# A change to a kernel

A Trainium2 kernel in Tile. Each change is traced through the code before it is run; then its result is given, and at the end why.

## The inputs

From the reference program:

~~~python
D_MODEL = 1024
BATCH = 1
SEQ = 256
DEPTH = 1
N_MEM = 256
HEAD_DIM = 64
N_GMLP_GROUPS = 6
N_FOX_HEADS = 6
N_MEM_HEADS = 4
D_GMLP = N_GMLP_GROUPS * HEAD_DIM
D_FOX = N_FOX_HEADS * HEAD_DIM
D_MEMQ = N_MEM_HEADS * HEAD_DIM
D_MIX = D_GMLP + D_FOX + D_MEMQ
D_IN = 2 * D_GMLP + 3 * D_FOX + N_FOX_HEADS + D_MEMQ
CHUNK = 128
Q_BLOCK = 128
D_FF = 4 * D_MODEL
RMS_EPS = 1e-6
NEG_INF = -1e30
DEPTH_2 = 2
N_MIXERS = 2
A_HEADS = 16
A_KV_HEADS = 2
A_HEAD_DIM = 64
WINDOW = 128
BLOCK = 128
NUM_BUCKETS = 32
MAX_DISTANCE = 128
B_HEADS = 16
Q_LORA = 256
KV_LORA = 128
QK_NOPE = 64
QK_ROPE = 32
V_DIM = 64
ROPE_BASE = 10000.0
D_FF_2 = 2816
EPS = 1e-6
NEG = -1e30
N_A_LAYERS = (DEPTH_2 + 1) // 2
N_B_LAYERS = DEPTH_2 // 2
A_IN_COLS = (A_HEADS + 2 * A_KV_HEADS) * A_HEAD_DIM
B_IN_COLS = Q_LORA + KV_LORA + QK_ROPE
_drawn_inputs = setup_inputs
def setup_inputs(seed=0):
    out = dict(first_inputs(seed))
    for name, value in second_inputs(seed + 1).items():
        if name != "x":
            out[name + "_2"] = value
    return out
def setup_inputs(seed=0):
    import zlib
    import numpy as np
    out = dict(_drawn_inputs(seed))
    spreads = {}
    factors = {'norm_mem': 8.0,
     'gmlp_v_norm': 3.056,
     'ffn_norm1_2': 3.314,
     'mix_norm_2': 3.024,
     'ffn_norm2_2': 3.421,
     'a_q_gain_2': 8.0,
     'a_k_gain_2': 8.0,
     'a_sinks_2': 4.31,
     'b_q_norm_2': 8.0,
     'b_kv_norm_2': 5.047,
     'b_q_gain_2': 8.0,
     'b_k_gain_2': 8.0}
    for name, (base, spread) in spreads.items():
        noise = np.random.default_rng([zlib.crc32(name.encode()), seed]).standard_normal(out[name].shape)
        drawn = base * np.exp(spread * noise) if base else spread * noise
        out[name] = __import__('jax').numpy.asarray(drawn.astype(out[name].dtype))
    for name, factor in factors.items():
        out[name] = (out[name] * factor).astype(out[name].dtype)
    return out
~~~

## The kernel

This version passes the check below. Parts that the changes do not touch are left out, as marked.

~~~python
from contextlib import ExitStack
import numpy as np
import concourse.bass as bass
import concourse.tile as tile
from concourse import mybir
from concourse._compat import with_exitstack
F32 = mybir.dt.float32
F32R = mybir.dt.float32r
BF16 = mybir.dt.bfloat16
I32 = mybir.dt.int32
AF = mybir.ActivationFunctionType
ALU = mybir.AluOpType
AX = mybir.AxisListType
P = 128
T = 256
D = 1024
KT = 8
EPS = 1e-6
NEG = -1e30
CHUNK_COLS = 2048
PART = 1024
STAGGER = 8
DN_CUT = 6
GAINS = ["norm_pre_mix", "norm_post_mix", "norm_pre_ffn", "norm_post_ffn", "norm_mem"]
GAINS2 = ["ffn_norm1_2", "mix_norm_2", "ffn_norm2_2"]
C_GV = 88
C_AQ, C_AK = 91, 92
C_BQN, C_BKVN = 93, 95
C_BQ, C_BK = 96, 97
C_THR = 98
C_BLK = 99
N_COLS = 101
# ... lines 33 to 38 stand in the diff
CW3 = float(np.float32(TWO_PI - CW1 - CW2))
MAGIC = 12582912.0
PI_LO = 3.1415925
@with_exitstack
def block_kernel(ctx: ExitStack, tc: tile.TileContext, a: dict, out: bass.AP, upto: int = 99):
    nc = tc.nc
    pool = lambda name, bufs, **kw: ctx.enter_context(tc.tile_pool(name=name, bufs=bufs, **kw))
    lead = pool("lead", 1)
    wp = pool("wp", 1)
    res = pool("res", 1)
    tp = pool("tp", 2)
    cst = pool("cst", 1)
    sm = pool("sm", 1)
    psp = pool("psp", 8, space=bass.MemoryType.PSUM)
    act, dve, gp, pe = nc.scalar, nc.vector, nc.gpsimd, nc.tensor
    def bank():
        return psp.tile([P, 512], F32, tag="ps", name="ps")
    order = []
    RAW, HL, AHEAD = 3, 6, 4
    class Stream:
        def __init__(self):
            self.nd = self.ns = self.ng = 0
            self.parts, self.hl, self.late = [], {}, None
        def total(self):
            return sum(len(c) for _, c in order)
        def dma(self):
            if self.nd >= len(order):
                return
            ap, cuts = order[self.nd]
            t = wp.tile([P, CHUNK_COLS], F32, tag="raw", bufs=RAW, name=f"raw{self.nd}")
# ... lines 69 to 72 left out
        def split(self, eng=dve):
            i = self.ns
            while len(self.parts) <= i and self.nd < len(order):
                self.dma()
            if i >= len(self.parts):
                return False
            t, n, last = self.parts[i]
            h = wp.tile([P, PART + STAGGER], F32R, tag=f"wh{i % HL}", name=f"wh{i}")
            lo = wp.tile([P, PART + STAGGER], F32R, tag=f"wl{i % HL}", name=f"wl{i}")
            act.copy(h[:, :n], t)
            self.hl[i] = (h, lo)
            self.ns += 1
            self.low(eng)
            self.late = (lo[:, :n], t, h[:, :n], last)
            return True
        def low(self, eng=dve):
            if self.late:
                lo, t, h, last = self.late
                eng.tensor_tensor(out=lo, in0=t, in1=h.bitcast(F32), op=ALU.subtract)
                if last:
                    self.dma()
            self.late = None
        def get(self, ahead=None):
            i = self.ng
            while self.ns < i + 1 + (AHEAD if ahead is None else ahead) and self.split():
                pass
            if self.ns <= i + 2 or self.ns == self.total():
# ... lines 100 to 108 stand in the diff
        for j, k in enumerate(kts):
            c = off + k * n
            s0, s1 = first and j == 0, last and j == len(kts) - 1
            pe.matmul(ps, lhsT=h[:, c:c + m], rhs=x[0][k], start=s0, stop=False)
            pe.matmul(ps, lhsT=h[:, c:c + m], rhs=x[1][k], start=False, stop=False)
            pe.matmul(ps, lhsT=lo[:, c:c + m], rhs=x[0][k], start=False, stop=s1)
    def mm_n(ps, w, off, n, x, tt, kts, first, last):
        h, lo = w
        ts = slice(tt * P, tt * P + P)
        for j, (k, kk) in enumerate(kts):
            c = off + kk * n
            s0, s1 = first and j == 0, last and j == len(kts) - 1
# ... lines 121 to 126 stand in the diff
    xl = [res.tile([P, T], F32R, name=f"xl{k}") for k in range(KT)]
    X = (xh, xl)
    lead.tile([P, 32], F32, name="fill")
    mhalf = lead.tile([P, 32], F32, name="mhalf")
    rbd = lead.tile([P, 3, 64], BF16, name="rbd")
    relb = lead.tile([P, 2, 16], F32, name="relb")
# ... lines 133 to 138 left out
    cols = cst.tile([P, N_COLS], F32, name="cols")
    rows = cst.tile([P, N_ROWS], F32, name="rows")
    posn = cst.tile([P, 2], I32, name="posn")
    gp.memset(mhalf, -0.5)
    ident = kon[:, K_ID:K_ID + P]
# ... lines 144 to 146 left out
    def gcol(i, k):
        return cols[:, i * KT + k:i * KT + k + 1]
    def g2(name, layer):
        return len(GAINS) + 2 * GAINS2.index(name) + layer
    def rstd_pow(dst, src, n):
        gp.tensor_tensor(out=dst, in0=src, in1=mhalf[:, :n], op=ALU.pow)
    def new_acc(tag="acc"):
        return tp.tile([P, T], F32, tag=tag, bufs=2 if tag == "acc" else 1, name=tag)
    def add_sq(acc, k, src):
        if k == 0:
            act.activation(out=acc, in_=src, func=AF.Square)
        else:
            sq = tp.tile([P, T], F32, tag="sq", name="sq")
            act.activation(out=sq, in_=src, func=AF.Square)
            gp.tensor_tensor(out=acc, in0=acc, in1=sq, op=ALU.add)
    def add_sq_gp(acc, k, src):
        sq = acc if k == 0 else tp.tile([P, T], F32, tag="sq", name="sq")
        gp.tensor_tensor(out=sq, in0=src, in1=src, op=ALU.mult)
# ... lines 165 to 169 left out
    def split_plain(h, lo, src):
        act.copy(h, src)
        dve.tensor_tensor(out=lo, in0=src, in1=h.bitcast(F32), op=ALU.subtract)
    def colsum(*accs):
        ps = bank()
        for tt in range(2):
            for i, acc in enumerate(accs):
                pe.matmul(ps[:, tt:tt + 1], lhsT=acc[:, tt * P:tt * P + P], rhs=ones[:, 0:1],
                          start=i == 0, stop=i == len(accs) - 1)
        return ps
    def norm_cols(*accs):
        ps = colsum(*accs)
        ms = sm.tile([P, 2], F32, tag="ms", bufs=3, name="ms")
        dve.tensor_scalar(out=ms, in0=ps[:, 0:2], scalar1=1.0 / D, scalar2=EPS, op0=ALU.mult, op1=ALU.add)
        rs = sm.tile([P, 2], F32, tag="rs", bufs=3, name="rs")
        rstd_pow(rs, ms, 2)
        return ms, rs
    def diag(col2):
        dg = tp.tile([P, T], F32, tag="dg", bufs=1, name="dg")
        for tt in range(2):
            dve.tensor_scalar(out=dg[:, tt * P:tt * P + P], in0=ident, scalar1=col2[:, tt:tt + 1], scalar2=None, op0=ALU.mult)
        return dg
    def bcast_ps(dg):
        ps = bank()
        pe.matmul(ps[:, :T], lhsT=ones, rhs=dg, start=True, stop=True)
        return ps
    def bcast(col2, tag="rb", dg=None):
        ps = bcast_ps(dg if dg is not None else diag(col2))
        rb = tp.tile([P, T], F32, tag=tag, bufs=1, name=tag)
        act.copy(rb, ps[:, :T])
        return rb
    late = []
    def prep(k, g, acc):
        act.activation(out=xh[k], in_=x[k], func=AF.Copy, scale=gcol(g, k))
        if acc is not None:
            add_sq(acc, k, x[k])
        prep_end()
        late.append((k, gcol(g, k)))
    def prep_end():
        while late:
            k, g = late.pop()
            dve.scalar_tensor_tensor(out=xl[k], in0=x[k], scalar=g, in1=xh[k].bitcast(F32), op0=ALU.mult, op1=ALU.subtract)
    def attn_exp(u):
        w0, w1 = u["w"]
        den = sm.tile([P, 2], F32, tag="den", bufs=3, name="den")
        pr = u["pp"].tile([P, w0 + w1], F32, tag="p", name="p")
        nm, scale = u["nm"], u.get("scale")
        for i, sl in enumerate((slice(0, w0), slice(w0, w0 + w1))):
            kw = {} if scale is None else {"scale": scale[i]}
            act.activation(out=pr[:, sl], in_=u["s"][:, sl], func=AF.Exp, bias=nm[:, i:i + 1],
                           accum_out=den[:, i:i + 1], **kw)
# ... lines 221 to 238 left out
        ps = bank()
# ... lines 240 to 251 left out
        st = u["pp"].tile([P, w0 + w1], F32, tag="pt", bufs=2, name="pt")
# ... lines 253 to 260 left out
        ps = opair[0]
# ... lines 262 to 272 left out
    class Pipe:
        def __init__(self, pp, oh, ol):
            self.units, self.n, self.pp, self.oh, self.ol = [], 0, pp, oh, ol
        def add(self, u):
            u["i"] = len(self.units)
            u["pp"] = self.pp
            self.units.append(u)
# ... lines 280 to 285 left out
        def step(self):
            i = self.n
            new, tail, tr, val = self.at(i), self.at(i - 1), self.at(i - 2), self.at(i - 3)
            self.score(i)
            self.score(i + 1)
            if tr:
                attn_t(tr)
            front = new["front"](new, new["ps"]) if new else []
            back = attn_tail(tail) if tail else []
            for op in front[:2] + back[:1] + front[2:4] + back[1:2] + front[4:] + back[2:]:
                op()
            if 1 in opair:
                opair.pop(1)()
            if new:
                attn_exp(new)
            if val:
                attn_o(val, self.oh, self.ol)
            ws.low()
            self.n += 1
            if self.done() and 1 in opair:
                opair.pop(1)()
        def done(self):
            return self.n >= len(self.units) + 3
# ... lines 309 to 315 stand in the diff
            al = [fa.tile([P, T], F32R, name=f"al{j}") for j in range(22)]
            def evac(j, g, u, rb):
                t = tp.tile([P, T], F32, tag="t", name="t")
                dve.tensor_tensor(out=t, in0=g, in1=rb, op=ALU.mult)
                s = ft.tile([P, T], F32, tag="s", name="s")
                act.activation(out=s, in_=t, func=AF.Silu)
# ... lines 322 to 343 stand in the diff
                mm_t(p[:, T:], ws.get(), 0, P, X, range(KT), True, True)
                evac(j, p[:, :T], p[:, T:], rb)
                if extra:
                    extra.pop(0)()
            nacc = new_acc()
            for d in range(KT):
                p = bank()
                for k0, n in ((0, DN_CUT), (DN_CUT, 11 - DN_CUT), (11, DN_CUT), (11 + DN_CUT, 11 - DN_CUT)):
                    mm_t(p[:, :T], ws.get(), 0, P, (ah[k0:], al[k0:]), range(n), k0 == 0, k0 == 11 + DN_CUT)
                t = tp.tile([P, T], F32, tag="t", name="t")
                dve.scalar_tensor_tensor(out=t, in0=p[:, :T], scalar=0.5, in1=rb, op0=ALU.mult, op1=ALU.mult)
                dve.tensor_tensor(out=x[d], in0=x[d], in1=t, op=ALU.add)
                if gnext is None:
                    nc.sync.dma_start(out=out[:, d, :], in_=x[d])
                else:
                    prep(d, gnext, nacc)
                    prep_end()
            return nacc
    def out_proj_start(pipe, oh, ol, sets):
        ps, w, todo = [bank() for _ in range(4)], [], []
        seen = 0
        for ks in sets:
            for d in range(4):
                if not seen:
                    w.append(ws.get(max(0, HL - 2 - d)))
                mm_t(ps[d][:, :T], w[d], 0, P, (oh, ol), ks, not seen, False)
                pipe.done() or pipe.step()
            seen = 1
        while not pipe.done():
            pipe.step()
        return ps, w
    def out_proj(pipe, oh, ol, sets, evac):
        ps, w = out_proj_start(pipe, oh, ol, sets[:-1])
        warm_table(AF.Silu)
        for d in range(KT):
            if d < 4:
                p = ps[d]
                mm_t(p[:, :T], w[d], 0, P, (oh, ol), sets[-1], False, True)
                ws.split()
            else:
                p = bank()
                mm_t(p[:, :T], ws.get(), 0, P, (oh, ol), sum(sets, []), True, True)
            if d == KT - 1:
                ws.low()
            evac(d, p[:, :T])
    def out_proj_add(pipe, oh, ol, sets, gnext):
        nacc = new_acc()
        def evac(d, p):
            dve.tensor_tensor(out=x[d], in0=x[d], in1=p, op=ALU.add)
            prep(d, gnext, nacc)
            if d == KT - 1:
# ... lines 395 to 409 stand in the diff
        dve.tensor_tensor(out=dr, in0=relb[:, 0], in1=relb[:, 1], op=ALU.subtract)
        for part in range(3):
            rt = sm.tile([P, 16], BF16, tag="rt", bufs=2, name="rt")
            dve.tensor_copy(rt, dr)
            for b in range(4):
                dve.tensor_copy(rbd[32 * b:32 * b + 32, part, 16 * b:16 * b + 16], rt[32 * b:32 * b + 32])
            if part < 2:
                dve.tensor_tensor(out=dr, in0=dr, in1=rt, op=ALU.subtract)
    def t5_mask(i, ns, o1):
        qt, sb = (0, i) if i < 4 else (1, i - 4)
        m = 8 // len(ns)
        for j, n in enumerate(ns):
            g = 8 * sb + m * j
            gp.tensor_tensor(out=n, in0=posr[:, None, qt * P:qt * P + P].to_broadcast([P, m, P]),
                             in1=posc[:, g:g + m, None].to_broadcast([P, m, P]), op=ALU.subtract)
            dve.tensor_scalar(out=o1[j], in0=n, scalar1=cols[:, C_THR:C_THR + 1], scalar2=None, op0=ALU.is_ge)
    def t5_mm(o1):
        m = 8 // len(o1)
        ps = bank()
        for g in range(8):
            for part in range(3):
                pe.matmul(ps[:, 64 * g:64 * g + 64], lhsT=o1[g // m][:, g % m, :], rhs=rbd[:, part, :],
                          start=part == 0, stop=part == 2)
        return ps
    def t5_evac(i, ps):
# ... lines 435 to 461 stand in the diff
            src = [a[nm][i, 0], a[nm][i, 1]] if len(a[nm].shape) == 4 else [a[nm][i]]
            for ap in src:
                n = ap.shape[-1]
                cut = cuts.get(nm) or ([DN_CUT * P, n] if nm.startswith("dn") else list(range(PART, n + 1, PART)))
                order.append((ap, cut))
    warm_table(AF.Exp)
    hot = tp.tile([P, 512], BF16, tag="t", name="hot")
    gp.memset(hot, 0.0)
    ph = bank()
    for i in range(N_HOT):
        pe.matmul(ph, lhsT=hot[:, :P], rhs=hot, start=True, stop=True)
    nc.sync.dma_start(out=cols, in_=a["cols"])
    ws.dma()
    for k in range(4):
        nc.sync.dma_start(out=x[k], in_=a["x"][:, k, :])
    ws.dma()
    for k in range(4, KT):
        nc.sync.dma_start(out=x[k], in_=a["x"][:, k, :])
    ws.dma()
# ... lines 481 to 485 left out
    with ExitStack() as es:
        mp = es.enter_context(tc.tile_pool(name="mix", bufs=1))
        pp = es.enter_context(tc.tile_pool(name="mixp", bufs=3))
# ... lines 489 to 492 left out
        uT = [mp.tile([P, T], F32, name=f"uT{i}") for i in range(3)]
        gv = [mp.tile([P, 384], F32, name=f"gv{i}") for i in range(2)]
        fv = [mp.tile([P, 384], F32, name=f"fv{i}") for i in range(2)]
        vm = [mp.tile([P, T], F32, name=f"vm{i}") for i in range(2)]
        oh = [mp.tile([P, T], F32R, name=f"oh{k}") for k in range(KT)]
        ol = [mp.tile([P, T], F32R, name=f"ol{k}") for k in range(KT)]
        wst = mp.tile([P, 6, P], F32, name="wst")
# ... lines 500 to 506 stand in the diff
        def tile_x(dst, ahead=None):
            mm_t(dst, ws.get(ahead), 0, P, X, range(KT), True, True)
        acc = new_acc()
        pf = [bank(), bank()]
        w = ws.get(0)
        for k in range(KT):
            split_to(xh[k], xl[k], x[k], gcol(0, k))
            add_sq_gp(acc, k, x[k])
            if k in (3, 7):
                ws.split()
            if k in (3, 7):
                ws.low()
        for c in range(4):
            for tt in range(2):
                mm_n(pf[tt][:, :390], w, 0, 390, X, tt, [(2 * c, 0), (2 * c + 1, 1)], c == 0, c == 3)
            w = ws.get(min(4, c + 2))
# ... lines 523 to 525 left out
        pq = [bank() for _ in range(3)]
        mm_t(pq[0][:, :T], w, 0, P, X, range(KT), True, True)
        ms_x, rs_x = norm_cols(acc)
        tile_x(pq[0][:, T:])
        dg = diag(rs_x)
        z = sm.tile([P, 2, 6], F32, tag="z", name="z")
        for tt in range(2):
# ... lines 533 to 543 left out
        for tt in range(2):
# ... lines 545 to 548 left out
        macc = new_acc("macc")
# ... lines 550 to 554 left out
        rb = bcast(rs_x, dg=dg)
# ... lines 556 to 605 left out
        pipe = Pipe(pp, oh, ol)
# ... lines 607 to 614 left out
        for i in range(2):
# ... lines 616 to 620 left out
            else:
                _, rs_m = norm_cols(macc)
# ... lines 623 to 637 left out
        for tt in range(2):
# ... lines 639 to 641 left out
        n5 = mp.tile([P, 2, 8, P], I32, tag="ml", name="n5")
        o5 = mp.tile([P, 4, 8, P], BF16, tag="mem", name="o5")
# ... lines 644 to 649 left out
        warm_table(AF.Gelu_apprx_tanh)
        gp.tensor_tensor(out=wst, in0=wst, in1=uone[:, None, :P].to_broadcast([P, 6, P]), op=ALU.mult)
        vs = sm.tile([P, 2, 6], F32, tag="vs", name="vs")
        pu = [bank(), bank()]
        for i in range(3):
            src = pu[i // 2][:, (i % 2) * T:(i % 2) * T + T]
            tile_x(src)
            if i == 0:
                vsq = []
                for tt in range(2):
                    act.activation(out=gv[tt], in_=pg[tt][:, :384], func=AF.Gelu_apprx_tanh, scale=rs_x[:, tt:tt + 1])
                    vsq.append(pp.tile([P, 512], F32, tag="s", bufs=2, name="vsq")[:, :384])
                    act.activation(out=vsq[tt], in_=gv[tt], func=AF.Square)
            pipe.step()
            if i == 0:
                for tt in range(2):
                    dve.tensor_reduce(out=vs[:, tt], in_=vsq[tt].rearrange("p (g d) -> p g d", g=6), axis=AX.X, op=ALU.add)
                dve.tensor_scalar(out=vs, in0=vs, scalar1=1.0 / 64, scalar2=EPS, op0=ALU.mult, op1=ALU.add)
                vr = sm.tile([P, 2, 6], F32, tag="vr", name="vr")
                rstd_pow(vr.rearrange("p a b -> p (a b)"), vs.rearrange("p a b -> p (a b)"), 12)
                for tt in range(2):
                    g3 = gv[tt].rearrange("p (g d) -> p g d", g=6)
                    gp.tensor_tensor(out=g3, in0=g3, in1=vr[:, tt, :, None].to_broadcast([P, 6, 64]), op=ALU.mult)
        for i in range(3):
            src = pu[i // 2][:, (i % 2) * T:(i % 2) * T + T]
# ... lines 675 to 706 stand in the diff
    if upto == 1:
        return dump()
    with ExitStack() as es:
        fa = es.enter_context(tc.tile_pool(name="f1a", bufs=1))
        ft = es.enter_context(tc.tile_pool(name="f1t", bufs=1))
        ah = [fa.tile([P, 2, T], F32R, name=f"ah{j}") for j in range(16)]
        al = [fa.tile([P, 2, T], F32R, name=f"al{j}") for j in range(16)]
        def ev_ff(j, p):
            t = ft.tile([P, 2 * T], F32, tag="t", name="t")
            act.activation(out=t, in_=p, func=AF.Relu)
# ... lines 717 to 738 stand in the diff
            ev_ff(j, p)
            if j == 11:
                _, rs_f = norm_cols(acc)
                r2 = sm.tile([P, 2], F32, tag="r2", name="r2")
                dve.tensor_tensor(out=r2, in0=rs_f, in1=rs_f, op=ALU.mult)
# ... lines 744 to 776 stand in the diff
        bias_b.append(es.enter_context(tc.tile_pool(name="biasb", bufs=1)).tile([P, 16, T], F32, name="biasb"))
        with tc.tile_pool(name="t5", bufs=1) as tp5:
            t5 = list(enumerate(t5, 4))
# ... lines 780 to 786 stand in the diff
                    if 8 <= j < 12:
                        n = tp5.tile([P, 8, P], I32, tag="n", name="n5")
# ... lines 789 to 805 stand in the diff
        pp = es.enter_context(tc.tile_pool(name="swap", bufs=3))
        qT = [mp.tile([P, T], F32, tag="qT", bufs=4, name=f"aq{i}") for i in range(KT)]
        kn = [mp.tile([P, 2, 2, 64], F32, name=f"akn{i}") for i in range(2)]
        kT = [mp.tile([P, T], F32, name=f"akT{i}") for i in range(2)]
        va = [mp.tile([P, P], F32, name=f"av{i}") for i in range(2)]
        oh = [mp.tile([P, T], F32R, name=f"oh{k}") for k in range(KT)]
        ol = [mp.tile([P, T], F32R, name=f"ol{k}") for k in range(KT)]
        rq = mp.tile([P, KT, 2, 2], F32, name="rq")
        ga = mp.tile([P, 32], F32, name="ga")[:, 0:1]
        dve.scalar_tensor_tensor(out=ga, in0=cols[:, C_AQ:C_AQ + 1], scalar=0.125, in1=cols[:, C_AK:C_AK + 1],
                                 op0=ALU.mult, op1=ALU.mult)
        warm_table(AF.Exp)
        w, w2 = ws.get(), ws.get()
        pk = [bank(), bank()]
        for tt in range(2):
            mm_n(pk[tt][:, :T], w, 0, T, X, tt, [(j, j) for j in range(4)], True, False)
            mm_n(pk[tt][:, :T], w2, 0, T, X, tt, [(4 + j, j) for j in range(4)], False, True)
        ms_x, rs_x = norm_cols(acc)
        ex = sm.tile([P, 2], F32, tag="ex", name="ex")
        dve.tensor_scalar(out=ex, in0=ms_x, scalar1=EPS, scalar2=None, op0=ALU.mult)
        ks = sm.tile([P, 2, 2], F32, tag="ks", name="ks")
        for tt in range(2):
            sq = tp.tile([P, T], F32, tag="sq", name="sq")
            act.activation(out=sq[:, :P], in_=pk[tt][:, :P], func=AF.Square)
            dve.tensor_reduce(out=ks[:, tt], in_=sq[:, :P].rearrange("p (h d) -> p h d", h=2), axis=AX.X, op=ALU.add)
# ... lines 831 to 835 left out
        for tt in range(2):
# ... lines 837 to 853 left out
        pipe = Pipe(pp, oh, ol)
# ... lines 855 to 881 left out
            qsq[i] = tp.tile([P, T], F32, tag="sq", name="sq")
# ... lines 883 to 891 left out
        acc = out_proj_add(pipe, oh, ol, [[0, 1, 2, 3], [4, 5], [6, 7]], g2("ffn_norm2_2", 0))
# ... lines 893 to 895 left out
    acc = ffn2(acc, g2("ffn_norm1_2", 1))
# ... lines 897 to 902 left out
        for tt in range(2):
# ... lines 904 to 925 left out
    acc = ffn2(acc, g2("mix_norm_2", 1), [lambda: None] * 5 + [rope_tables])
    if upto == 6:
        return dump()
    with ExitStack() as es:
        mp = es.enter_context(tc.tile_pool(name="mla", bufs=1))
        pp = es.enter_context(tc.tile_pool(name="mlap", bufs=3))
# ... lines 932 to 939 left out
        oh = [mp.tile([P, T], F32R, name=f"oh{k}") for k in range(KT)]
        ol = [mp.tile([P, T], F32R, name=f"ol{k}") for k in range(KT)]
# ... lines 942 to 946 left out
        w, w2 = ws.get(), ws.get()
# ... lines 948 to 953 left out
        sqv = tp.tile([P, T], F32, tag="sq", name="sq")
# ... lines 955 to 959 left out
        w, wk, w2 = ws.get(), ws.get(), ws.get()
# ... lines 961 to 968 left out
        for tt in range(2):
# ... lines 970 to 972 left out
        for tt in range(2):
# ... lines 974 to 985 left out
        csq = tp.tile([P, T], F32, tag="sq", name="sq")
# ... lines 987 to 1011 left out
            s1 = sm.tile([P, 2, 8], F32, tag="s1", bufs=2, name="s1")
# ... lines 1013 to 1041 left out
        def q_rope(b, eng=dve):
# ... lines 1043 to 1065 left out
        pipe = Pipe(pp, oh, ol)
        def head(h, eng=dve):
# ... lines 1068 to 1076 left out
            pipe.add(dict(q=qt_, k=kt_, v=[vb[0][:, 64 * h:64 * h + 64], vb[1][:, 64 * h:64 * h + 64]],
                          w=(P, T), front=front_mla, o=h,
                          scale=[rqb[:, h // 4, 0, h % 4:h % 4 + 1], rqb[:, h // 4, 1, h % 4:h % 4 + 1]]))
# ... lines 1080 to 1155 left out
        acc = out_proj_add(pipe, oh, ol, [[0, 1, 2, 3], [4, 5], [6, 7]], g2("ffn_norm2_2", 1))
# ... lines 1157 to 1159 left out
def _kp(w):
    w = np.asarray(w)
    k, f = w.shape
    return w.reshape(k // P, P, f).transpose(1, 0, 2)
def _tiles(w, per):
    v = _kp(w)
    _, kt, f = v.shape
    n = f // P
    v = v.reshape(P, kt, n, P).transpose(2, 0, 1, 3).reshape(n // per, per, P, kt * P)
    return np.ascontiguousarray(v.transpose(0, 2, 1, 3).reshape(n // per, P, per * kt * P))
def _down(w):
    v = _kp(w)
    _, kt, f = v.shape
    v = v.reshape(P, 2, kt // 2, f // P, P).transpose(3, 1, 0, 2, 4)
    return np.ascontiguousarray(v.reshape(f // P, 2, P, kt // 2 * P))
def _nat(w, parts):
    v = _kp(w)
    _, kt, f = v.shape
    v = v.reshape(P, parts, kt // parts, f).transpose(1, 0, 2, 3)
    return np.ascontiguousarray(v.reshape(parts, P, kt // parts * f))
def _gate_up(g, u):
    g, u = _tiles(g, 1), _tiles(u, 1)
    return np.ascontiguousarray(np.concatenate([g, u], axis=2))
def pack(i):
# ... lines 1184 to 1186 left out
    fm = lambda t: np.ascontiguousarray(t.reshape(T, KT, P).transpose(2, 1, 0))
    o["x"] = fm(i["x"][0])
    o["mem"] = fm(i["mem"][0])
    win, wkv = i["w_in"][0], i["w_mem_kv"][0]
    o["w1q"] = _tiles(win[:, 768:1536], 1)
    o["w1f"] = _nat(win[:, 1536:1926], 4)
    o["w1k"] = _tiles(np.concatenate([win[:, 1926:2182], wkv[:, :256]], axis=1), 2)
# ... lines 1194 to 1202 stand in the diff
            o[f"gu{n}"] = _gate_up(i[f"ffn{f}_wg_2"][layer], i[f"ffn{f}_wu_2"][layer])
            o[f"dn{n}"] = _down(i[f"ffn{f}_wd_2"][layer])
            n += 1
    aw = i["a_w_in_2"][0]
    o["aq"] = _tiles(aw[:, :1024], 2)
    o["akv"] = _nat(aw[:, 1024:], 1)
    o["a_out"] = _tiles(i["a_w_out_2"][0], 2)
    bw = i["b_w_in_2"][0]
    o["bin1"] = np.ascontiguousarray(np.concatenate([_tiles(bw[:, 256:384], 1), _nat(bw[:, 384:416], 1)], axis=2))
    uq = i["b_w_uq_2"][0]
    q = [_nat(np.ascontiguousarray(uq[:, 384 * j:384 * j + 384]), 1) for j in range(4)]
    kv = i["b_w_ukv_2"][0].reshape(128, 16, 2, 64)
    kn, vn = np.ascontiguousarray(kv[:, :, 0]).reshape(1, 128, 1024), np.ascontiguousarray(kv[:, :, 1]).reshape(1, 128, 1024)
    bq = _tiles(bw[:, :256], 1)
    o["bmix"] = np.concatenate([bq[:1], kn], axis=2)
    o["bq1"] = bq[1:]
    o["uqv0"] = np.concatenate([vn[:, :, :512], q[0], q[1]], axis=2)
    o["uqv1"] = np.concatenate([q[2], vn[:, :, 512:], q[3]], axis=2)
    o["b_out"] = _tiles(i["b_w_out_2"][0], 2)
    c = np.zeros((P, N_COLS), f32)
    gains = [i[g][0] for g in GAINS] + [i[g][layer] for g in GAINS2 for layer in range(2)]
    for j, g in enumerate(gains):
        c[:, 8 * j:8 * j + 8] = g.reshape(KT, P).T
    c[:, C_GV:C_GV + 3] = i["gmlp_v_norm"][0].reshape(3, P).T
# ... lines 1227 to 1260 left out
    rb = i["rel_bias_2"]
# ... lines 1262 to 1279 left out
~~~

## The check

Each version is built for the chip and then run in the instruction-level simulator with its race detector on. The run must end, and the outputs must be finite and agree with the reference within bounds. A version can fail by a data race, a semaphore race, a deadlock, NaN or inf, wrong values, a read of memory that it has not written, or a refusal by the build. The simulator fills memory that was never written with NaN and refuses most reads of bytes that still belong to an earlier tile. Tile gives a tile its slot at its first write; tiles of one tag take their slots in the order in which the code first writes them, while other ready work may be reordered; a deadlock over slots is found when the kernel is built.

## Change 1, to the kernel above

~~~diff
--- before.py
+++ after.py
@@ -33,6 +33,7 @@
 R_FORGET, R_SINK, R_QG, R_KG, R_FREQ, N_ROWS = 0, 6, 22, 54, 86, 102
 K_ID, K_U = 0, 128
 N_HOT = 10
+MIX_ORDER = [3, 4, 5, 6, 7, 0, 1, 2]
 TWO_PI = float(2 * np.pi)
 CW1 = 6.28125
 CW2 = float(np.float32(np.round((TWO_PI - CW1) * 2**21) / 2**21))
@@ -100,9 +101,6 @@
                 self.low()
             self.ng += 1
             return self.hl.pop(i)
-        def fill(self):
-            while self.ns < self.ng + HL and self.split(gp):
-                pass
     ws = Stream()
     def mm_t(ps, w, off, n, x, kts, first, last, m=P):
         h, lo = w
@@ -121,6 +119,18 @@
             pe.matmul(ps, lhsT=x[0][k][:, ts], rhs=h[:, c:c + n], start=s0, stop=False)
             pe.matmul(ps, lhsT=x[1][k][:, ts], rhs=h[:, c:c + n], start=False, stop=False)
             pe.matmul(ps, lhsT=x[0][k][:, ts], rhs=lo[:, c:c + n], start=False, stop=s1)
+    def mm_y(banks, w, n, x, kts, first, last):
+        for tt in range(2):
+            for j in range(len(banks[tt])):
+                h, lo = w
+                ts = slice(tt * P, tt * P + P)
+                for i, k in enumerate(kts):
+                    c = (i * len(banks[tt]) + j) * n
+                    s0, s1 = first and i == 0, last and i == len(kts) - 1
+                    ps = banks[tt][j][:, :n]
+                    pe.matmul(ps, lhsT=x[0][k][:, ts], rhs=h[:, c:c + n], start=s0, stop=False)
+                    pe.matmul(ps, lhsT=x[1][k][:, ts], rhs=h[:, c:c + n], start=False, stop=False)
+                    pe.matmul(ps, lhsT=x[0][k][:, ts], rhs=lo[:, c:c + n], start=False, stop=s1)
     ctx.enter_context(tc.manual_schedule())
     x = [res.tile([P, T], F32, name=f"x{k}") for k in range(KT)]
     xh = [res.tile([P, T], F32R, name=f"xh{k}") for k in range(KT)]
@@ -309,7 +319,7 @@
     def warm_table(func):
         t = sm.tile([P, 1], F32, tag="warm", name="warm")
         act.activation(out=t, in_=mhalf[:, 0:1], func=func)
-    def ffn2(acc, gnext, extra=(), start=None, more=()):
+    def ffn2(acc, gnext, extra=(), begun=None):
         extra = list(extra)
         with tc.tile_pool(name="ffa", bufs=1) as fa, tc.tile_pool(name="fft", bufs=2) as ft:
             ah = [fa.tile([P, T], F32R, name=f"ah{j}") for j in range(22)]
@@ -322,22 +332,25 @@
                 f = tp.tile([P, T], F32, tag="f", name="f")
                 dve.tensor_tensor(out=f, in0=u, in1=s, op=ALU.mult)
                 split_plain(ah[j], al[j], f)
-            w, w2 = ws.get(), ws.get()
-            p0, p1 = bank(), bank()
-            lo7, hi = range(KT - 1), [KT - 1]
-            mm_t(p0[:, :T], w, 0, P, X, lo7, True, False)
-            mm_t(p1[:, :T], w2, 0, P, X, lo7, True, False)
-            if start:
-                start()
-            mm_t(p0[:, :T], w, 0, P, X, hi, False, True)
-            mm_t(p1[:, :T], w2, 0, P, X, hi, False, True)
-            p2 = bank()
-            mm_t(p2[:, :T], ws.get(), 0, P, X, range(KT), True, True)
-            ms, rs = norm_cols(acc, *more)
-            mm_t(p2[:, T:], ws.get(), 0, P, X, range(KT), True, True)
-            rb = bcast(rs)
-            evac(0, p0[:, :T], p1[:, :T], rb)
-            evac(1, p2[:, :T], p2[:, T:], rb)
+            if begun:
+                rb = bcast(norm_cols(acc)[1])
+                for j, p in enumerate(begun):
+                    evac(j, p[:, :T], p[:, T:], rb)
+            else:
+                w, w2 = ws.get(), ws.get()
+                p0, p1 = bank(), bank()
+                lo7, hi = range(KT - 1), [KT - 1]
+                mm_t(p0[:, :T], w, 0, P, X, lo7, True, False)
+                mm_t(p1[:, :T], w2, 0, P, X, lo7, True, False)
+                mm_t(p0[:, :T], w, 0, P, X, hi, False, True)
+                mm_t(p1[:, :T], w2, 0, P, X, hi, False, True)
+                p2 = bank()
+                mm_t(p2[:, :T], ws.get(), 0, P, X, range(KT), True, True)
+                ms, rs = norm_cols(acc)
+                mm_t(p2[:, T:], ws.get(), 0, P, X, range(KT), True, True)
+                rb = bcast(rs)
+                evac(0, p0[:, :T], p1[:, :T], rb)
+                evac(1, p2[:, :T], p2[:, T:], rb)
             for j in range(2, 22):
                 p = bank()
                 mm_t(p[:, :T], ws.get(), 0, P, X, range(KT), True, True)
@@ -395,15 +408,42 @@
                 prep_end()
         out_proj(pipe, oh, ol, sets, evac)
         return nacc
-    def y_evac(d, p, y, yacc, gi):
-        if d == KT - 1:
-            sq = tp.tile([P, T], F32, tag="sq", name="sq")
-            act.activation(out=sq, in_=p, func=AF.Square)
-        else:
-            sq = None
-            add_sq(yacc, d, p)
-        act.activation(out=y[d], in_=p, func=AF.Copy, scale=gcol(gi, d))
-        return sq
+    def y_copy(ps, y, ss, tt, h, junk):
+        act.activation(out=junk, in_=ps, func=AF.Square, accum_out=ss[:, h, tt:tt + 1])
+        dve.tensor_copy(y[tt][:, 512 * h:512 * h + 512], ps)
+    def post_scale(rs, r2=None):
+        dg = tp.tile([P, T], F32, tag="dg", bufs=1, name="dg")
+        for tt in range(2):
+            kw = dict(scalar2=None, op0=ALU.mult) if r2 is None else dict(scalar2=r2[:, tt:tt + 1], op0=ALU.mult, op1=ALU.mult)
+            dve.tensor_scalar(out=dg[:, tt * P:tt * P + P], in0=ident, scalar1=rs[:, tt:tt + 1], **kw)
+        return dg
+    class PostAdd:
+        def __init__(self, y, dg, gi, gnext, acc):
+            self.y, self.dg, self.gi, self.gnext, self.acc, self.n = y, dg, gi, gnext, acc, 0
+        def turn(self):
+            d = self.n
+            if d >= KT:
+                return
+            self.n += 1
+            ps = bank()
+            for tt in range(2):
+                pe.matmul(ps[:, tt * P:tt * P + P], lhsT=self.y[tt][:, d * P:d * P + P], rhs=self.dg[:, tt * P:tt * P + P],
+                          start=True, stop=True)
+            dve.scalar_tensor_tensor(out=x[d], in0=ps[:, :T], scalar=gcol(self.gi, d), in1=x[d], op0=ALU.mult, op1=ALU.add)
+            prep(d, self.gnext, self.acc)
+            if d == KT - 1:
+                prep_end()
+        def products(self, outs, w):
+            self.turn()
+            self.turn()
+            for k in range(KT):
+                self.turn()
+                for i, (p, wi) in enumerate(zip(outs, w)):
+                    mm_t(p, wi, 0, P, X, [k], k == 0 and i % 2 == 0, k == KT - 1 and i % 2 == 1)
+                if k == 3:
+                    ws.split()
+                if k == 4:
+                    ws.low()
     def rel_parts():
         gp.memset(rbd, 0.0)
         dr = sm.tile([P, 16], F32, tag="dr", name="dr")
@@ -435,27 +475,12 @@
         dst, o = (bias_a, 32 * i) if i < 4 else (bias_b[0], 32 * (i - 4))
         dve.tensor_tensor(out=dst[:, :, o:o + 32], in0=ps.rearrange("p (s h) -> p h s", h=16),
                           in1=smask[:, None, 32 * i:32 * i + 32].to_broadcast([P, 16, 32]), op=ALU.add)
-    def post_add(y, rb, gnext):
-        def add(d):
-            dve.tensor_tensor(out=y[d], in0=y[d], in1=rb, op=ALU.mult)
-            eng = dve if d < 2 else gp
-            eng.tensor_tensor(out=x[d], in0=x[d], in1=y[d], op=ALU.add)
-            act.activation(out=xh[d], in_=x[d], func=AF.Copy, scale=gcol(gnext, d))
-            late.append((d, gcol(gnext, d)))
-        for d in range(KT):
-            add(d)
-            if d > 1:
-                k, g = late.pop(0)
-                dve.scalar_tensor_tensor(out=xl[k], in0=x[k], scalar=g, in1=xh[k].bitcast(F32), op0=ALU.mult, op1=ALU.subtract)
-        late.reverse()
-        prep_end()
-        return new_acc()
     seq = [("w1f", 0, 4), ("w1q", 0, 6), ("w1k", 0, 2), ("w1m", 0, 1), ("w1v", 0, 2), ("w1u", 0, 3),
-           ("w_out1", 0, 4), ("ff1", 0, 16), ("ff2", 0, 8), ("gu0", 0, 22), ("dn0", 0, 8),
+           ("w_out1", 0, 4), ("ff1", 0, 16), ("ff2", 0, 16), ("gu0", 0, 22), ("dn0", 0, 8),
            ("akv", 0, 1), ("aq", 0, 4), ("a_out", 0, 4), ("gu1", 0, 22), ("dn1", 0, 8),
            ("gu2", 0, 22), ("dn2", 0, 8), ("bin1", 0, 1), ("bmix", 0, 1), ("bq1", 0, 1), ("uqv0", 0, 1), ("uqv1", 0, 1),
            ("b_out", 0, 4), ("gu3", 0, 22), ("dn3", 0, 8)]
-    cuts = {"w1f": [780], "w1v": [768, 1536], "ff2": [1024, 2048], "bin1": [1024, 1280], "uqv0": [512, 1280, 2048],
+    cuts = {"w1f": [780], "w1v": [768, 1536], "bin1": [1024, 1280], "uqv0": [512, 1280, 2048],
             "uqv1": [768, 1280, 2048]}
     for nm, i0, i1 in seq:
         for i in range(i0, i1):
@@ -500,7 +525,8 @@
         bsb = mp.tile([P, 3, P], F32, name="bsb")
         mem_ = mp.tile([P, KT, T], F32, tag="mem", name="mem")
         mem = [mem_[:, k] for k in range(KT)]
-        mh = [mp.tile([P, T], F32R, tag=f"mh{k}", name=f"mh{k}") for k in range(KT)]
+        mh_ = mp.tile([P, KT, T], F32R, tag="mh", name="mh")
+        mh = [mh_[:, k] for k in range(KT)]
         ml_ = mp.tile([P, KT, T], F32R, tag="ml", name="ml")
         ml = [ml_[:, k] for k in range(KT)]
         M = (mh, ml)
@@ -675,32 +701,49 @@
             t = pp.tile([P, 512], F32, tag="s", bufs=2, name="ut")[:, :T]
             dve.tensor_tensor(out=t, in0=src, in1=rb, op=ALU.mult)
             act.activation(out=uT[i], in_=t, func=AF.Gelu_apprx_tanh)
-        for j in range(3):
-            pm = bank()
-            for g in (2 * j, 2 * j + 1):
-                r = slice(64 * (g % 2), 64 * (g % 2) + 64)
-                for tt in range(2):
-                    pe.matmul(pm[r, tt * P:tt * P + P], lhsT=gv[tt][:, 64 * g:64 * g + 64], rhs=wst[:, g, :],
-                              start=True, stop=True)
-            t = tp.tile([P, T], F32, tag="t", name="t")
-            dve.scalar_tensor_tensor(out=t.rearrange("p (c t) -> p c t", c=2), in0=pm[:, :T].rearrange("p (c t) -> p c t", c=2),
-                                     scalar=cols[:, C_GV + j:C_GV + j + 1],
-                                     in1=bsb[:, j:j + 1, :].to_broadcast([P, 2, P]), op0=ALU.mult, op1=ALU.add)
-            f = tp.tile([P, T], F32, tag="f", name="f")
-            gp.tensor_tensor(out=f, in0=t, in1=uT[j], op=ALU.mult)
-            split_plain(oh[j], ol[j], f)
-        yacc = new_acc("macc")
-        ysq = []
-        ys = [mp.tile([P, T], F32, tag=f"mh{k}", name=f"y{k}") for k in range(KT)]
-        out_proj(pipe, oh, ol, [[3, 4, 5, 6, 7], [0, 1, 2]], lambda d, p: ysq.append(y_evac(d, p, ys, yacc, 1)))
-        t5 = [t5_mm([o5[:, 0]])]
-        _, rs_y = norm_cols(yacc, ysq[-1])
-        t5 += [t5_mm([o5[:, i]]) for i in (1, 2)]
-        dg = diag(rs_y)
-        ws.fill()
-        rb = bcast_ps(dg)[:, :T]
-        t5.append(t5_mm([o5[:, 3]]))
-        acc = post_add(ys, rb, 2)
+        def gmlp_out():
+            for j in range(3):
+                pm = bank()
+                for g in (2 * j, 2 * j + 1):
+                    r = slice(64 * (g % 2), 64 * (g % 2) + 64)
+                    for tt in range(2):
+                        pe.matmul(pm[r, tt * P:tt * P + P], lhsT=gv[tt][:, 64 * g:64 * g + 64], rhs=wst[:, g, :],
+                                  start=True, stop=True)
+                t = tp.tile([P, T], F32, tag="t", name="t")
+                dve.scalar_tensor_tensor(out=t.rearrange("p (c t) -> p c t", c=2), in0=pm[:, :T].rearrange("p (c t) -> p c t", c=2),
+                                         scalar=cols[:, C_GV + j:C_GV + j + 1],
+                                         in1=bsb[:, j:j + 1, :].to_broadcast([P, 2, P]), op0=ALU.mult, op1=ALU.add)
+                f = tp.tile([P, T], F32, tag="f", name="f")
+                gp.tensor_tensor(out=f, in0=t, in1=uT[j], op=ALU.mult)
+                split_plain(oh[j], ol[j], f)
+        while not pipe.done():
+            pipe.step()
+        y_ = mp.tile([P, 2, D], F32, tag="mh", name="y")
+        y = [y_[:, tt] for tt in range(2)]
+        ss = sm.tile([P, 2, 2], F32, tag="ss", name="ss")
+        py = [[bank() for _ in range(2)] for _ in range(2)]
+        for i, k in enumerate(MIX_ORDER):
+            if i == 5:
+                gmlp_out()
+                warm_table(AF.Silu)
+            mm_y(py, ws.get(), 512, (oh, ol), [k], i == 0, i == KT - 1)
+        ws.low()
+        for tt in range(2):
+            for h in range(2):
+                junk = pp.tile([P, 512], F32, tag="s", bufs=2, name="junk")
+                y_copy(py[tt][h], y, ss, tt, h, junk)
+        t5 = [t5_mm([o5[:, i]]) for i in range(2)]
+        ms = sm.tile([P, 2], F32, tag="ms", bufs=3, name="ms")
+        dve.tensor_tensor(out=ms, in0=ss[:, 0], in1=ss[:, 1], op=ALU.add)
+        dve.tensor_scalar(out=ms, in0=ms, scalar1=1.0 / D, scalar2=EPS, op0=ALU.mult, op1=ALU.add)
+        rs_y = sm.tile([P, 2], F32, tag="rs", bufs=3, name="rs")
+        rstd_pow(rs_y, ms, 2)
+        t5 += [t5_mm([o5[:, i]]) for i in (2, 3)]
+        dg = post_scale(rs_y)
+        acc = new_acc()
+        w = [ws.get(HL - 2 - i) for i in range(4)]
+        p = [bank() for _ in range(2)]
+        PostAdd(y, dg, 1, 2, acc).products([b[:, o:o + T] for b in p for o in (0, T)], w)
     def dump():
         for d in range(KT):
             nc.sync.dma_start(out=out[:, d, :], in_=x[d])
@@ -717,22 +760,11 @@
             f = ft.tile([P, 2 * T], F32, tag="f", name="f")
             dve.tensor_tensor(out=f, in0=t, in1=t, op=ALU.mult)
             split_plain(ah[j].rearrange("p a t -> p (a t)"), al[j].rearrange("p a t -> p (a t)"), f)
-        w = [ws.get(), ws.get()]
-        p = [bank(), bank()]
-        for k in range(KT):
-            for i in range(2):
-                mm_t(p[i][:, :T], w[i], 0, P, X, [k], k == 0, k == KT - 1)
-        for i in range(2):
-            t = ft.tile([P, 2 * T], F32, tag="t", name="t")
-            act.activation(out=t[:, :T], in_=p[i][:, :T], func=AF.Relu)
-            f = ft.tile([P, 2 * T], F32, tag="f", name="f")
-            dve.tensor_tensor(out=f[:, :T], in0=t[:, :T], in1=t[:, :T], op=ALU.mult)
-            split_plain(ah[0][:, i], al[0][:, i], f[:, :T])
-        for j in range(1, 16):
-            if j < 5:
-                t5_evac(j - 1, t5[j - 1])
-            if 2 <= j < 2 + KT:
-                add_sq(acc, j - 2, x[j - 2])
+        for j in range(2):
+            ev_ff(j, p[j])
+        for j in range(2, 16):
+            if j < 6:
+                t5_evac(j - 2, t5[j - 2])
             p = bank()
             mm_t(p[:, :T], ws.get(), 0, P, X, range(KT), True, True)
             mm_t(p[:, T:], ws.get(), 0, P, X, range(KT), True, True)
@@ -744,33 +776,37 @@
         AH = [ah[j // 2][:, j % 2] for j in range(32)]
         AL = [al[j // 2][:, j % 2] for j in range(32)]
         n5 = [ft.tile([P, 4, P], I32, tag=g, name="n5") for g in "tf"]
-        ys = [ft.tile([P, T], F32, name=f"y{k}") for k in range(KT)]
+        y = [ft.tile([P, D], F32, name=f"y{tt}") for tt in range(2)]
         half = lambda pl, **kw: pl.tile([P, 4, P], BF16, name="o5", **kw)
         o5 = [[half(ft, tag=f"o5{i}{j}") for j in range(2)] for i in range(2)] + [[half(tp, tag=g) for j in range(2)] for g in "tf"]
-        yacc = new_acc("macc")
-        for d in range(KT):
-            if d < 4:
-                t5_mask(4 + d, n5, o5[d])
-            p = bank()
-            for k0 in range(0, 32, 8):
-                mm_t(p[:, :T], ws.get(), 0, P, (AH[k0:], AL[k0:]), range(8), k0 == 0, k0 == 24)
-            ysq = y_evac(d, p[:, :T], ys, yacc, 3)
-        ws.low()
-        t5 = [t5_mm(o5[0])]
-        ps = colsum(yacc, ysq)
-        t5 += [t5_mm(o5[i]) for i in (1, 2)]
-        r4 = sm.tile([P, 2], F32, tag="r4", name="r4")
-        dve.scalar_tensor_tensor(out=r4, in0=r2, scalar=1.0 / D, in1=r2, op0=ALU.mult, op1=ALU.mult)
-        dve.tensor_tensor(out=r4, in0=r4, in1=ps[:, 0:2], op=ALU.mult)
-        dve.tensor_scalar(out=r4, in0=r4, scalar1=EPS, scalar2=None, op0=ALU.add)
+        ss = sm.tile([P, 2, 2], F32, tag="ss", name="ss")
+        m = sm.tile([P, 2], F32, tag="r4", name="r4")
         fy = sm.tile([P, 2], F32, tag="fy", name="fy")
-        rstd_pow(fy, r4, 2)
-        dve.tensor_tensor(out=fy, in0=fy, in1=r2, op=ALU.mult)
-        dg = diag(fy)
-        ws.fill()
-        rb = bcast_ps(dg)[:, :T]
-        t5.append(t5_mm(o5[3]))
-        acc = post_add(ys, rb, g2("ffn_norm1_2", 0))
+        c2 = sm.tile([P, 2], F32, tag="c2", name="c2")
+        dve.tensor_scalar(out=c2, in0=r2, scalar1=1.0 / D, scalar2=None, op0=ALU.mult)
+        dve.tensor_tensor(out=c2, in0=c2, in1=r2, op=ALU.mult)
+        for h in range(2):
+            py = [[bank()], [bank()]]
+            for i in range(16):
+                if h == 0 and i % 4 == 0:
+                    t5_mask(4 + i // 4, n5, o5[i // 4])
+                mm_y(py, ws.get(), 512, (AH, AL), [2 * i, 2 * i + 1], i == 0, i == 15)
+            if h:
+                ws.low()
+            for tt in range(2):
+                junk = ft.tile([P, 2 * T], F32, tag="tf"[tt], name="junk")
+                y_copy(py[tt][0], y, ss, tt, h, junk)
+        t5 = [t5_mm(o5[i]) for i in range(2)]
+        dve.tensor_tensor(out=m, in0=ss[:, 0], in1=ss[:, 1], op=ALU.add)
+        dve.tensor_tensor(out=m, in0=m, in1=c2, op=ALU.mult)
+        dve.tensor_scalar(out=m, in0=m, scalar1=EPS, scalar2=None, op0=ALU.add)
+        rstd_pow(fy, m, 2)
+        t5 += [t5_mm(o5[i]) for i in (2, 3)]
+        dg = post_scale(fy, r2)
+        acc = new_acc()
+        w = [ws.get(HL - 2 - i) for i in range(4)]
+        p = [bank() for _ in range(2)]
+        PostAdd(y, dg, 3, g2("ffn_norm1_2", 0), acc).products([b[:, o:o + T] for b in p for o in (0, T)], w)
     if upto == 2:
         return dump()
     with ExitStack() as es:
@@ -780,7 +816,7 @@
             o5 = {}
             def t5_step(j):
                 def f():
-                    if t5 and j > 8:
+                    if t5:
                         t5_evac(*t5.pop(0))
                     if j - 1 in o5:
                         t5.append((j - 1, t5_mm([o5.pop(j - 1)])))
@@ -789,17 +825,7 @@
                         o5[j] = tp5.tile([P, 8, P], BF16, tag="o5", bufs=2, name="o5")
                         t5_mask(j, [n], [o5[j]])
                 return f
-            acc2 = new_acc("macc")
-            def start():
-                for _ in range(2):
-                    t5_evac(*t5.pop(0))
-                sq = [acc, tp5.tile([P, T], F32, name="sq1"), tp5.tile([P, T], F32, name="sq2"), tp5.tile([P, T], F32, name="sq3"),
-                      acc2] + [tp5.tile([P, T], F32, name=f"sq{k}") for k in range(5, KT)]
-                for k in (0, 4, 1, 5, 2, 6, 3, 7):
-                    act.activation(out=sq[k], in_=x[k], func=AF.Square)
-                    if k % 4:
-                        (gp if k < 4 else dve).tensor_tensor(out=sq[k // 4 * 4], in0=sq[k // 4 * 4], in1=sq[k], op=ALU.add)
-            acc = ffn2(acc, g2("mix_norm_2", 0), [t5_step(j) for j in range(8, 16)], start, [acc2])
+            acc = ffn2(acc, g2("mix_norm_2", 0), [t5_step(j) for j in range(4, 16)], p)
         if upto == 3:
             return dump()
         mp = es.enter_context(tc.tile_pool(name="swa", bufs=1))
@@ -1194,9 +1220,10 @@
     o["w1m"] = _nat(wkv[:, 256:512], 1)
     o["w1v"] = _nat(win[:, 384:768], 2)
     o["w1u"] = _tiles(win[:, 0:384], 1)
-    o["w_out1"] = _tiles(i["w_out"][0], 2)
+    o["w_out1"] = np.ascontiguousarray(_kp(i["w_out"][0])[:, MIX_ORDER].reshape(P, 4, 2 * D).transpose(1, 0, 2))
     o["ff1"] = _tiles(i["w_ff1"][0], 2)
-    o["ff2"] = _down(i["w_ff2"][0])
+    v = _kp(i["w_ff2"][0]).reshape(P, 8, 4, 2, 512).transpose(3, 1, 0, 2, 4)
+    o["ff2"] = np.ascontiguousarray(v.reshape(16, P, 2048))
     n = 0
     for layer in range(2):
         for f in (1, 2):
~~~

### Trace

**Step 1. Hunks in order.**
- `MIX_ORDER`: a host and kernel constant, a permutation of 0..7.
- `Stream.fill` is removed.
- `mm_y` is added: token-major products, with `banks[tt][j]` holding 512 columns.
- `ffn2`: `start` and `more` go; `begun` brings two finished banks.
- `y_evac` is removed. `y_copy`, `post_scale` and `PostAdd` are added (tag `dg`, PSUM tag `ps`, `x`, `xh`, `xl`, `acc`).
- `post_add` is removed; `ff2` goes from 8 to 16 in `seq` and loses its cut entry.
- `mh`: eight tags become one `[P, KT, T]` tile, tag `mh`.
- Mix end: `gmlp_out`, the pipe drain, `y_` on tag `mh`, `ss`, four `py` banks, four `t5` banks, `PostAdd`.
- ff1 start: `ev_ff(j, p[j])` for two j; `t5_evac` moves to j = 2..5.
- ff2: `y` as two `[P, D]` tiles, junk on tags `t` and `f`, `c2`, `PostAdd`.
- `t5_step`: loses `j > 8`; its range is now 4..15.
- `pack`: new layouts for `w_out1` and `ff2`.

**Step 2. Does the `w_out1` layout match `mm_y`?** `_kp` gives [128, 8, 1024]. Permuted and reshaped to (128, 4, 2048), then transposed, it is (4, 128, 2048). Each 1024-column part is one k with all 1024 outputs. In the kernel, `mm_y(py, ws.get(), 512, (oh, ol), [k], ...)` takes c = 0 for j=0 and 512 for j=1. Trip 0 uses k=3, trip 4 k=7, trip 5 k=0, trip 7 k=2, the packed order. Eight gets meet eight parts.

**Step 3. Does `ff2` match?** (P, 8, 4, 2, 512) transposed by (3,1,0,2,4) is (2, 8, P, 4, 512): half h, group of four k, 512 outputs per k. It has three dims, so `src = [a[nm][i]]` applies, 16 times. The default cut is `range(1024, 2049, 1024)`, giving 32 parts of two k each. The loop does 2 × 16 gets with kts `[2i, 2i+1]` and c = 0, 512. For h=1, i=15 that is part 31, k = 30 and 31.

**Step 4. Weight slots.** `wh{i % 6}` has one slot per residue. Let i0 be the first part of `w = [ws.get(HL - 2 - i) for i in range(4)]`. The last `mm_y` get left ns = i0+4. The four calls use ahead 4, 3, 2, 1, each bounding ns at i0+5, so only part i0+4 is split, into the slot of i0-2, whose matmuls are already emitted. At k == 3, `ws.split()` writes i0+5 into the slot of i0-1, the last `mm_y` part, also emitted. Six tiles are then live, and i0+6 comes only at the next `ws.get()`, after all `products`. No copy waits on a later matmul.

Could a `lo` be read before it is written? At the fourth get, i+2 = i0+5, so `if self.ns <= i + 2` runs `low()`. Part i0+5 gets its `lo` by `ws.low()` at k == 4. Written in time.

**Step 5. Part counts downstream.** ff1: 32 parts, taken as 4 plus 14 × 2. gu0: 44 parts, 4 plus 20 × 2. `_gate_up` puts gate then up in each chunk, so `w` is gate0, up0, gate1, up1, and the outs `p0[:, :T]`, `p0[:, T:]`, `p1[:, :T]`, `p1[:, T:]` match `evac(j, p[:, :T], p[:, T:], rb)`.

**Step 6. Accumulation in `products`.** Two groups share one bank and interleave over k. At k=0, i=0 starts and clears the whole bank's written bits. At i=1, `k == 0 and i % 2 == 0` is false, so its first matmul finds clear bits in columns 256..511 and overwrites. From k=1 on, both add. This is the idiom the Trainium skill's PSUM page allows: first_mm only on the first matmul in the bank, with disjoint columns. Even i never gets stop, and that page states last_mm has no observable effect on hardware. Values come out right.

In `PostAdd.turn` two starts hit one bank, but each is a complete single product; clearing bits leaves the data.

**Step 7. Is `xl[k]` ready for k?** `prep` runs `prep_end()` for the previous column, then appends its own. Two turns precede the loop, so `xl[0]` is written in turn 1. At k=0, turn 2 writes `xl[1]`. At k=5, turn 7 writes `xl[6]`, and `if d == KT - 1: prep_end()` writes `xl[7]`. At k=6 and 7 `turn` returns. Every operand is produced before its matmul.

**Step 8. PSUM slots.** Mix end: four `py`, plus up to three `pm` inside `gmlp_out`, then up to four `t5` beside `py`: eight at most. After `y_copy`, four `t5`, two `p` and rotating `turn` banks: two slots remain for the rotation, each freed by the DVE read. At ffn2 entry: four `t5` + two `begun` + the column sum + the broadcast is eight, and `t5` is not needed for those to drain. Does free reuse hold, rather than strict rotation? The language's scheduler allocates from a free pool, so long-lived banks do not block the rest. No cycle.

**Step 9. ACT and DVE on one bank.** `y_copy` has `act.activation(... in_=ps ...)` and `dve.tensor_copy(..., ps)`, reads by two engines. The Trainium skill's PSUM page says even read against read collides. Tile's bank tracker serializes any same-bank pair of two engines within a tensor, so they are ordered.

**Step 10. Tags.** `mh_` and `y_` are both 8 KiB, the old total. `mh` readers are the memory products; the lines writing and reading `mh` are left out, but the sibling `ml_` has the same slice form and its tag is already handed to `n5`. `y_` waits for release. In ff2, junk on ft `t`/`f` follows `n5`'s last read at h=0, i=12. `o5[2]`, `o5[3]` hold both tp slots of `t` and `f`; nothing takes tp `t`/`f` until ffn2, after `t5_mm`. `dg` has one buffer, and ffn2's `diag` follows the last `turn`. New `sm` tiles are a few bytes.

**Step 11. Arithmetic.** `ss[:, h, tt]` summed over h gives per-token sums. Mix: rs = (ss/D + EPS)^-0.5, and out[feature, token] = y·rs, times `gcol(1, d)`, added to `x`. ff: c2 = r2²/D, m = ss·c2 + EPS, the diagonal is fy·r2; the same as the removed `r4` path. `scalar_tensor_tensor` has one PSUM input. `pow` on GpSimd touches only SBUF. `accum_out` into fresh `ss` matches `den`.

**Step 12. Norm sums and masks.** The removed `add_sq(acc, j - 2, ...)` is replaced by `prep(d, self.gnext, self.acc)`; `acc` is complete before `norm_cols(acc)` at j=11 and in `begun`. `t5_step`: j=4..7 evacuate indices 4..7; j=8 makes mask 8; j=9 multiplies 8; j=10 evacuates 8; j=13 evacuates 11. Twelve callbacks fit in twenty trips.

**Step 13. Order of `oh`.** The pipe is drained before k=3, and `gmlp_out` writes `oh[0..2]` at i == 5, before k=0. Callers of removed names in left-out lines cannot be seen; all printed uses are gone.

**Step 14. Weighing.** No fault was found. The riskiest new access is the interleaved pair of groups per bank in `products`, closed by `k == 0 and i % 2 == 0` with i=0 issued first. The forecast is a pass, with residual risk in unseen lines.

Verdict before the run: it passes the check (chance of passing: 86 in 100).

### Result

The version passed the check.

## Why change 1 passed

A near version deadlocked:

~~~text
DeadlockException: Deadlock detected!
Tile wh37_1627 (needed by I-1629, InstTensorCopy from kernel.py::83) is waiting for a slot of tag 'wh1' of pool 'wp' (bufs=1); all of that tag's slots are held by wh31_1393.
Tile raw28_1863 (needed by I-1864, InstDMACopy from kernel.py::70) is waiting for a slot of tag 'raw' of pool 'wp' (bufs=3); all of that tag's slots are held by raw25_1466, raw26_1497, raw27_1631.
If the tiles on a line above must be live at the same time, raise bufs= for their tag or give some of them another tag.
  line 1298, in kernel: with tile.TileContext(nc) as tc:
~~~

From that version to this one:

~~~diff
--- before.py
+++ after.py
@@ -439,6 +439,10 @@
             for k in range(KT):
                 self.turn()
-                for p, wi in zip(outs, w):
-                    mm_t(p, wi, 0, P, X, [k], k == 0, k == KT - 1)
+                for i, (p, wi) in enumerate(zip(outs, w)):
+                    mm_t(p, wi, 0, P, X, [k], k == 0 and i % 2 == 0, k == KT - 1 and i % 2 == 1)
+                if k == 3:
+                    ws.split()
+                if k == 4:
+                    ws.low()
     def rel_parts():
         gp.memset(rbd, 0.0)
@@ -738,5 +742,5 @@
         dg = post_scale(rs_y)
         acc = new_acc()
-        w = [ws.get() for _ in range(4)]
+        w = [ws.get(HL - 2 - i) for i in range(4)]
         p = [bank() for _ in range(2)]
         PostAdd(y, dg, 1, 2, acc).products([b[:, o:o + T] for b in p for o in (0, T)], w)
@@ -801,5 +805,5 @@
         dg = post_scale(fy, r2)
         acc = new_acc()
-        w = [ws.get() for _ in range(4)]
+        w = [ws.get(HL - 2 - i) for i in range(4)]
         p = [bank() for _ in range(2)]
         PostAdd(y, dg, 3, g2("ffn_norm1_2", 0), acc).products([b[:, o:o + T] for b in p for o in (0, T)], w)
~~~

The weak place is the four weight parts that stay live through `products`. Slot `wh{i % HL}` holds one tile per residue, six in all, and the low tiles likewise.

By the cuts, the first part of `ff1` is 31. In the near version the four `ws.get()` calls used `AHEAD` 4, so the fourth asked for splits until ns = 34 + 1 + 4 = 39, up to part 38. Part 37 shares residue 1 with part 31, and part 31 is only read by matmuls that come later in `products`. So `act.copy(h[:, :n], t)` for part 37 waits on them, while those matmuls need `xh`, written by ACT work that `prep` emits after that copy. The message names exactly this: `wh37_1627` waits for `wh1`, held by `wh31_1393`. The raw line likely follows, since the held raw tiles wait on those splits.

`ws.get(HL - 2 - i)` bounds all four calls at ns = 36. Part 36 is split only at `if k == 3`, into part 30's slot, whose matmuls are already emitted; `ws.low()` at k == 4 finishes it. Part 37 is first split after `products`.

The near version also started all four outs at k == 0, two per bank, so on a chip the second start would clear the first's bits and lose its k = 0 term: not run. The new `i % 2` tests prevent that.

On a chip. No chip run of this version is shown, and a pass in the simulator leaves that open.

The trace in hindsight. The forecast was right. Step 4 decided it: with i0 = 31 it bounds ns at 36, puts part 35 in part 29's slot and part 36 in part 30's, and leaves part 37 for after `products`, which is exactly the near version's deadlock avoided. Step 6 closed the other changed lines, the shared-bank starts. The pass settles the doubts on left-out lines in the simulator: the `mh` readers in step 10 and the callers of removed names in step 13. Step 8 rested on a free pool, and the pass fits that.

To carry over. When a change holds several streamed weight tiles live across a later loop, count the prefetch bound of each get against the slots per residue, and check that no copy queued before the loop needs a slot that only the loop frees, where the loop itself needs work queued behind that copy.
